# Attention query tiles are visited in a permuted order, and the residual scaling before the second layer norm moves to the scalar engine with a shorter combine

A Trainium2 kernel in raw Bass, reviewed for correctness before it was run.

## The reference

~~~python
import math
import jax, jax.numpy as jnp
from jax import lax
import numpy as np
D_MODEL = 1024
BATCH = 1
SEQ = 512
DEPTH = 2
CHUNK = 64
Q_BLOCK = 128
DSA_Q_BLOCK = 64
ROPE_THETA = 10000.0
HEAD_DIM = 64
LN_EPS = 1e-5
DIFF_HEADS = 4
DIFF_V_DIM = 2 * HEAD_DIM
DSA_HEADS = 8
IDX_HEADS = 4
DSA_TOPK_MAX = 256
IDX_W_SCALE = (IDX_HEADS * HEAD_DIM) ** -0.5
FOX_HEADS = 8
N_BRANCH = 3
BRANCH_WIDTH = 512
N_EXPERTS = 32
N_GROUPS = 4
EXPERTS_PER_GROUP = N_EXPERTS // N_GROUPS
TOP_K = 2
D_EXPERT = 512
MOE_BLOCK = 128
DEEPNORM_ALPHA = (2 * DEPTH) ** 0.25
DEEPNORM_BETA = (8 * DEPTH) ** -0.25
DIFF_QK_WIDTH = DIFF_HEADS * 2 * HEAD_DIM
DIFF_V_WIDTH = DIFF_HEADS * DIFF_V_DIM
DSA_WIDTH = DSA_HEADS * HEAD_DIM
IDX_Q_WIDTH = IDX_HEADS * HEAD_DIM
FOX_WIDTH = FOX_HEADS * HEAD_DIM
IN_SPLITS = (DIFF_QK_WIDTH, DIFF_QK_WIDTH, DIFF_V_WIDTH,
             DSA_WIDTH, DSA_WIDTH, DSA_WIDTH,
             IDX_Q_WIDTH, HEAD_DIM, IDX_HEADS,
             FOX_WIDTH, FOX_WIDTH, FOX_WIDTH, FOX_HEADS,
             N_BRANCH * D_MODEL)
IN_WIDTH = sum(IN_SPLITS)
kernel_name = 'hybrid_diff_dsa_fox_grouped_moe'
def layer_norm(x, g, b):
    xf = x.astype(jnp.float32)
    mu = jnp.mean(xf, axis=-1, keepdims=True)
    var = jnp.mean(jnp.square(xf - mu), axis=-1, keepdims=True)
    return ((xf - mu) * lax.rsqrt(var + LN_EPS) * g + b).astype(x.dtype)
def rms_norm(x, g):
    xf = x.astype(jnp.float32)
    y = xf * lax.rsqrt(jnp.mean(jnp.square(xf), axis=-1, keepdims=True) + LN_EPS)
    return (y * g).astype(x.dtype)
def rope_tables(positions, dim, dtype):
    inv = ROPE_THETA ** (-jnp.arange(0, dim, 2, dtype=jnp.float32) / dim)
    ang = positions.astype(jnp.float32)[..., None] * inv
    return jnp.cos(ang).astype(dtype), jnp.sin(ang).astype(dtype)
def apply_rope(x, cos, sin):
    shp = cos.shape[:2] + (1,) * (x.ndim - 3) + cos.shape[-1:]
    c, s = cos.reshape(shp), sin.reshape(shp)
    half = x.shape[-1] // 2
    x1, x2 = x[..., :half], x[..., half:]
    return jnp.concatenate([x1 * c - x2 * s, x2 * c + x1 * s], axis=-1)
def to_blocks(x, size):
    B, S = x.shape[:2]
    return jnp.moveaxis(x.reshape((B, S // size, size) + x.shape[2:]), 1, 0)
def from_blocks(x):
    x = jnp.moveaxis(x, 0, 1)
    return x.reshape((x.shape[0], x.shape[1] * x.shape[2]) + x.shape[3:])
def chunk_visible(qpos, kpos):
    return kpos[None, :] < (qpos[:, None] // CHUNK + 1) * CHUNK
def diff_attention(q, k, v, lam, norm_g, lam_init):
    B, S = q.shape[:2]
    nb = S // Q_BLOCK
    scale = HEAD_DIM ** -0.5
    kpos = jnp.arange(S)
    def block(args):
        qb, i = args
        vis = chunk_visible(i * Q_BLOCK + jnp.arange(Q_BLOCK), kpos)
        sc = jnp.einsum('bqhmd,bkhmd->bhmqk', qb, k).astype(jnp.float32) * scale
        p = jax.nn.softmax(jnp.where(vis, sc, -jnp.inf), axis=-1)
        a = p[:, :, 0] - lam * p[:, :, 1]
        return jnp.einsum('bhqk,bkhd->bqhd', a.astype(v.dtype), v)
    o = from_blocks(lax.map(block, (to_blocks(q, Q_BLOCK), jnp.arange(nb))))
    o = rms_norm(o, norm_g) * (1.0 - lam_init)
    return o.reshape(B, S, DIFF_V_WIDTH)
def dsa_attention(q, k, v, iq, ik, iw):
    B, S = q.shape[:2]
    topk = min(DSA_TOPK_MAX, S // 4)
    nb = S // DSA_Q_BLOCK
    scale = HEAD_DIM ** -0.5
    kpos = jnp.arange(S)
    gather = jax.vmap(lambda t, idx: t[idx])
    def block(args):
        qb, iqb, iwb, i = args
        vis = chunk_visible(i * DSA_Q_BLOCK + jnp.arange(DSA_Q_BLOCK), kpos)
        logits = jnp.einsum('bqhd,bkd->bqhk', iqb, ik).astype(jnp.float32)
        score = jnp.einsum('bqh,bqhk->bqk', iwb.astype(jnp.float32), jax.nn.relu(logits))
        score = jnp.where(vis, score, -jnp.inf)
        top_val, top_idx = lax.top_k(score, topk)
        valid = jnp.isfinite(top_val)
        kg = gather(k, top_idx)
        vg = gather(v, top_idx)
        sc = jnp.einsum('bqhd,bqkhd->bhqk', qb, kg).astype(jnp.float32) * scale
        p = jax.nn.softmax(jnp.where(valid[:, None], sc, -jnp.inf), axis=-1)
        return jnp.einsum('bhqk,bqkhd->bqhd', p.astype(v.dtype), vg)
    o = lax.map(block, (to_blocks(q, DSA_Q_BLOCK), to_blocks(iq, DSA_Q_BLOCK),
                        to_blocks(iw, DSA_Q_BLOCK), jnp.arange(nb)))
    return from_blocks(o).reshape(B, S, DSA_WIDTH)
def forgetting_attention(q, k, v, log_f):
    B, S = q.shape[:2]
    nb = S // Q_BLOCK
    scale = HEAD_DIM ** -0.5
    kpos = jnp.arange(S)
    c = lax.cumsum(log_f, axis=1)
    cT = jnp.transpose(c, (0, 2, 1))
    def block(args):
        qb, cqb, i = args
        qpos = i * Q_BLOCK + jnp.arange(Q_BLOCK)
        causal = kpos[None, :] <= qpos[:, None]
        sc = jnp.einsum('bqhd,bkhd->bhqk', qb, k).astype(jnp.float32) * scale
        sc = sc + jnp.transpose(cqb, (0, 2, 1))[..., None] - cT[:, :, None, :]
        p = jax.nn.softmax(jnp.where(causal, sc, -jnp.inf), axis=-1)
        return jnp.einsum('bhqk,bkhd->bqhd', p.astype(v.dtype), v)
    o = lax.map(block, (to_blocks(q, Q_BLOCK), to_blocks(c, Q_BLOCK), jnp.arange(nb)))
    return from_blocks(o).reshape(B, S, FOX_WIDTH)
def hybrid_mixer(x, cos, sin, w_in, b_forget, diff_lam, diff_norm_g, w_br, w_o, lam_init):
    B, S, D = x.shape
    z = x @ w_in
    split_at = np.cumsum(IN_SPLITS)[:-1].tolist()
    dq, dk, dv, sq, sk, sv, iq, ik, iw, fq, fk, fv, ff, g = jnp.split(z, split_at, axis=-1)
    dq = apply_rope(dq.reshape(B, S, DIFF_HEADS, 2, HEAD_DIM), cos, sin)
    dk = apply_rope(dk.reshape(B, S, DIFF_HEADS, 2, HEAD_DIM), cos, sin)
    lamf = diff_lam.astype(jnp.float32)
    lam = (jnp.exp(jnp.sum(lamf[0] * lamf[1])) - jnp.exp(jnp.sum(lamf[2] * lamf[3]))
           + lam_init)
    o_diff = diff_attention(dq, dk, dv.reshape(B, S, DIFF_HEADS, DIFF_V_DIM),
                            lam, diff_norm_g, lam_init)
    sq = apply_rope(sq.reshape(B, S, DSA_HEADS, HEAD_DIM), cos, sin)
    sk = apply_rope(sk.reshape(B, S, DSA_HEADS, HEAD_DIM), cos, sin)
    iq = apply_rope(iq.reshape(B, S, IDX_HEADS, HEAD_DIM), cos, sin)
    ik = apply_rope(ik, cos, sin)
    o_dsa = dsa_attention(sq, sk, sv.reshape(B, S, DSA_HEADS, HEAD_DIM),
                          iq, ik, iw * IDX_W_SCALE)
    log_f = jax.nn.log_sigmoid(ff.astype(jnp.float32) + b_forget)
    o_fox = forgetting_attention(fq.reshape(B, S, FOX_HEADS, HEAD_DIM),
                                 fk.reshape(B, S, FOX_HEADS, HEAD_DIM),
                                 fv.reshape(B, S, FOX_HEADS, HEAD_DIM), log_f)
    gates = jax.nn.sigmoid(g.astype(jnp.float32)).astype(x.dtype).reshape(B, S, N_BRANCH, D)
    y = (gates[:, :, 0] * (o_diff @ w_br[0])
         + gates[:, :, 1] * (o_dsa @ w_br[1])
         + gates[:, :, 2] * (o_fox @ w_br[2]))
    return y @ w_o
def grouped_moe(x, w_router, b_router, w_gate, w_up, w_down):
    B, S, D = x.shape
    T = B * S
    A = T * TOP_K
    xt = x.reshape(T, D)
    aff = jax.nn.sigmoid((xt @ w_router).astype(jnp.float32))
    sel = (aff + b_router.astype(jnp.float32)).reshape(T, N_GROUPS, EXPERTS_PER_GROUP)
    grp_score = jnp.sum(lax.top_k(sel, 2)[0], axis=-1)
    g_idx = jnp.argmax(grp_score, axis=-1).astype(jnp.int32)
    in_grp = jnp.take_along_axis(sel, g_idx[:, None, None], axis=1)[:, 0]
    _, loc = lax.top_k(in_grp, TOP_K)
    e_idx = g_idx[:, None] * EXPERTS_PER_GROUP + loc
    wts = jnp.take_along_axis(aff, e_idx, axis=1)
    wts = wts / jnp.sum(wts, axis=-1, keepdims=True)
    flat_e = e_idx.reshape(A)
    order = jnp.argsort(flat_e)
    e_sorted = flat_e[order]
    tok_sorted = order // TOP_K
    w_sorted = wts.reshape(A)[order]
    counts = jnp.bincount(flat_e, length=N_EXPERTS)
    padded = (counts + MOE_BLOCK - 1) // MOE_BLOCK * MOE_BLOCK
    pad_end = jnp.cumsum(padded)
    pad_start = pad_end - padded
    start = jnp.cumsum(counts) - counts
    dest = pad_start[e_sorted] + jnp.arange(A) - start[e_sorted]
    R = -(-A // MOE_BLOCK) * MOE_BLOCK + N_EXPERTS * MOE_BLOCK
    nblk = R // MOE_BLOCK
    row_tok = jnp.full((R,), T, dtype=tok_sorted.dtype).at[dest].set(tok_sorted)
    x_rows = jnp.concatenate([xt, jnp.zeros((1, D), xt.dtype)], axis=0)[row_tok]
    x_rows = x_rows.reshape(nblk, MOE_BLOCK, D)
    blk_e = jnp.minimum(jnp.searchsorted(pad_end, jnp.arange(nblk) * MOE_BLOCK, side='right'),
                        N_EXPERTS - 1)
    def expert_block(args):
        xb, e = args
        h = jax.nn.silu(xb @ w_gate[e]) * (xb @ w_up[e])
        return h @ w_down[e]
    y_rows = lax.map(expert_block, (x_rows, blk_e)).reshape(R, D)
    y = y_rows[dest] * w_sorted[:, None].astype(x.dtype)
    return jnp.zeros((T, D), x.dtype).at[tok_sorted].add(y).reshape(B, S, D)
def setup_inputs(seed: int = 0) -> dict:
    key = jax.random.key(seed)
    ks = jax.random.split(key, 20)
    def nrm(k, shape, scale):
        return jax.random.normal(k, shape, jnp.float32) * scale
    x = nrm(ks[0], (BATCH, SEQ, D_MODEL), 1.0)
    offset = jax.random.randint(ks[1], (BATCH, 1), 0, SEQ, dtype=jnp.int32)
    positions = offset + jnp.arange(SEQ, dtype=jnp.int32)[None, :]
    return {
        'x': x,
        'positions': positions,
        'ln_in_g': 1.0 + nrm(ks[2], (D_MODEL,), 0.02),
        'ln_in_b': nrm(ks[3], (D_MODEL,), 0.02),
        'w_in': nrm(ks[4], (DEPTH, D_MODEL, IN_WIDTH), D_MODEL ** -0.5),
        'b_forget': 3.0 + nrm(ks[5], (DEPTH, FOX_HEADS), 0.5),
        'diff_lam': nrm(ks[6], (DEPTH, 4, HEAD_DIM), 0.1),
        'diff_norm_g': 1.0 + nrm(ks[7], (DEPTH, DIFF_V_DIM), 0.02),
        'w_br': nrm(ks[8], (DEPTH, N_BRANCH, BRANCH_WIDTH, D_MODEL),
                    BRANCH_WIDTH ** -0.5 * DEEPNORM_BETA),
        'w_o': nrm(ks[9], (DEPTH, D_MODEL, D_MODEL), D_MODEL ** -0.5 * DEEPNORM_BETA),
        'ln1_g': 1.0 + nrm(ks[10], (DEPTH, D_MODEL), 0.02),
        'ln1_b': nrm(ks[11], (DEPTH, D_MODEL), 0.02),
        'w_router': nrm(ks[12], (D_MODEL, N_EXPERTS), D_MODEL ** -0.5),
        'b_router': nrm(ks[13], (N_EXPERTS,), 0.01),
        'w_gate': nrm(ks[14], (DEPTH, N_EXPERTS, D_MODEL, D_EXPERT), D_MODEL ** -0.5),
        'w_up': nrm(ks[15], (DEPTH, N_EXPERTS, D_MODEL, D_EXPERT), D_MODEL ** -0.5),
        'w_down': nrm(ks[16], (DEPTH, N_EXPERTS, D_EXPERT, D_MODEL),
                      D_EXPERT ** -0.5 * DEEPNORM_BETA),
        'ln2_g': 1.0 + nrm(ks[17], (DEPTH, D_MODEL), 0.02),
        'ln2_b': nrm(ks[18], (DEPTH, D_MODEL), 0.02),
    }
def reference(x, positions, ln_in_g, ln_in_b, w_in, b_forget, diff_lam, diff_norm_g,
              w_br, w_o, ln1_g, ln1_b, w_router, b_router, w_gate, w_up, w_down,
              ln2_g, ln2_b):
    cos, sin = rope_tables(positions, HEAD_DIM, x.dtype)
    h = layer_norm(x, ln_in_g, ln_in_b)
    for l in range(DEPTH):
        lam_init = 0.8 - 0.6 * math.exp(-0.3 * l)
        m = hybrid_mixer(h, cos, sin, w_in[l], b_forget[l], diff_lam[l], diff_norm_g[l],
                         w_br[l], w_o[l], lam_init)
        h = layer_norm(DEEPNORM_ALPHA * h + m, ln1_g[l], ln1_b[l])
        f = grouped_moe(h, w_router, b_router, w_gate[l], w_up[l], w_down[l])
        h = layer_norm(DEEPNORM_ALPHA * h + f, ln2_g[l], ln2_b[l])
    return h
_drawn_inputs = setup_inputs
def setup_inputs(seed=0):
    import zlib
    import numpy as np
    out = dict(_drawn_inputs(seed))
    spreads = {}
    factors = {'diff_norm_g': 3.552}
    for name, (base, spread) in spreads.items():
        noise = np.random.default_rng([zlib.crc32(name.encode()), seed]).standard_normal(out[name].shape)
        drawn = base * np.exp(spread * noise) if base else spread * noise
        out[name] = __import__('jax').numpy.asarray(drawn.astype(out[name].dtype))
    for name, factor in factors.items():
        out[name] = (out[name] * factor).astype(out[name].dtype)
    return out
~~~

## The kernel before

This version passed the check below.

Parts that the change does not touch are left out, as marked.

~~~python
import math
from contextlib import ExitStack
import numpy as np
import concourse.bass as bass
from concourse import mybir
ALU = mybir.AluOpType
ACT = mybir.ActivationFunctionType
AX = mybir.AxisListType
F32 = mybir.dt.float32
BF16 = mybir.dt.bfloat16
I32 = mybir.dt.int32
F32R = mybir.dt.float32r
U32 = mybir.dt.uint32
P = 128
T = 512
NT = T // P
D = 1024
KD = D // P
DEPTH = 2
HD = 64
CHUNK = 64
EPS = 1e-5
ALPHA = (2 * DEPTH) ** 0.25
SCALE = HD ** -0.5
NEG = -1e30
TAKEN = -3e38
TOPK = 128
NEXP = 32
NGRP = 4
EPG = NEXP // NGRP
DE = 512
FE = DE // P
BW = 512
KB = BW // P
IDX_H = 4
W_IN = 8012
COL = dict(dq=0, dk=512, dv=1024, sq=1536, sk=2048, sv=2560, iq=3072, ik=3328, iw=3392,
           fq=3396, fk=3908, fv=4420, ff=4932, g=4940)
BRANCHES = ("f", "d", "s")
WBR = dict(d=0, s=1, f=2)
PAIRS = 4
NSTEP = PAIRS * NT
CAP = 80
NOV = (2 * T - 1) // CAP
OVQ = (T - 1) // CAP
NBLK = NEXP + NOV
EPT = 4
NTURN = NEXP // EPT
RING = 4
PIECE = 4096
CROWS = 72
UNIT = PIECE // 4
MAGIC = 12582912.0
PI_LO = 3.1415925
C1, C2 = 6.28125, 0.0019350051879882812
# ... lines 56 to 102 left out
def trunk(nc, book, ins, out):
# ... lines 104 to 106 left out
    C = CAP
    x_rows = nc.dram_tensor("x_rows", [NBLK * C, D], F32).ap()
    y_rows = nc.dram_tensor("y_rows", [NBLK * C, D], F32).ap()
    with ExitStack() as ctx:
        def sb(name, shape, dt=F32):
            return ctx.enter_context(nc.sbuf_tensor(name, shape, dt))
        def signal(name, turns=NTURN):
            return Signal(book, name, ctx.enter_context(nc.semaphore(name)), turns)
        ps = ctx.enter_context(nc.psum_tensor("ps", [P, 8, 512], F32))
        bank = [Bank(book, b, ps[:, b, :], ctx.enter_context(nc.semaphore(f"bank{b}_full")),
                     ctx.enter_context(nc.semaphore(f"bank{b}_read"))) for b in range(8)]
# ... lines 118 to 177 left out
        RT = 14336
# ... lines 179 to 215 left out
        idle = ctx.enter_context(nc.semaphore("idle"))
# ... lines 217 to 245 left out
        ssq_ready = signal("ssq_ready")
        rms_ready = signal("rms_ready")
        y_ready = signal("y_ready")
        aff_ready = signal("aff_ready")
        hot_ready = signal("hot_ready")
        slot_ready = signal("slot_ready")
        scattered = signal("scattered")
        xin_land = [signal(f"xin_land{n}") for n in range(2)]
        y_stored = [signal(f"y_stored{n}") for n in range(2)]
        ysb_free = [signal(f"ysb_free{n}") for n in range(2)]
        got_land = [signal(f"got_land{t}") for t in range(NT)]
        got_used = signal("got_used")
        sched_ready = signal("sched_ready")
        over_w = signal("over_w")
        over_x = signal("over_x")
        over_t = signal("over_t")
        over_xT = signal("over_xT")
        over_gu = signal("over_gu")
        over_act = signal("over_act")
        over_h = signal("over_h")
        over_y = signal("over_y")
        over_ye = signal("over_ye")
        over_st = signal("over_st")
        pieces = ["idx"]
        for b in BRANCHES:
# ... lines 271 to 298 left out
            if key is None:
                eng.wait_ge(unit_used.sem, unit_used.at((name, q), l))
            else:
                b = book.where.get(key, 0)
                eng.wait_ge(bank[b].full.sem, bank[b].full.at(key, l))
        last_reader = {"wo0": ("m", NT - 1, 1), "wo1": ("m", NT - 1, 1)}
        for b in BRANCHES:
            last_reader[b + "br"] = ("br", b, KD - 1)
        def expert_slot(e, m):
            return (3 * e + m + 1) % RING
        def width(t):
            return (t + 1) * P
        def tok(t):
            return slice(t * P, (t + 1) * P)
        with nc.Block() as block:
            def over_load(sp, one, j, b):
                sp.wait_ge(over_y.sem, over_y.value("over", 0, 0, b))
                alone(sp)
                e = sp.value_load(sched[0:1, bass.ds(j + 1, 1)], min_val=0, max_val=NEXP - 1)
                for s, w in enumerate((w_gate, w_up, w_down)):
                    src = w[one, bass.ds(e, 1)].rearrange("o q (k p) c -> p (o q k) c", p=P)
                    sp.dma_start(cols(s, FE if s == 2 else KD), src).then_inc(over_w.sem, over_w.tick(by=16))
                sp.wait_ge(over_y.sem, over_y.value("over", 1, 0, b))
                alone(sp)
            def alone(eng):
# ... lines 324 to 341 left out
            def _(sp):
                book.scope = "pre"
                sp.dma_start(r1.bitcast(I32), positions[0].partition_broadcast(P)).then_inc(
                    pos_land.sem, pos_land.tick("all", 16))
                sp.dma_start(cf[:, :], c_f32).then_inc(pos_land.sem, pos_land.tick("all", 16))
                sp.dma_start(h[:, :, :], x[0].rearrange("(t p) d -> p t d", p=P)).then_inc(
                    x_land.sem, x_land.tick("all", 16))
                for src, dst in ((c_bf16, cb[:, :]),
# ... lines 350 to 352 left out
                                 (ln_in_b.partition_broadcast(P), ln_b)):
                    sp.dma_start(dst, src).then_inc(const_land.sem, const_land.tick("all", 16))
                count_blocks(sp)
                with sp.Fori(0, DEPTH) as l:
# ... lines 357 to 368 left out
                    for n, name in enumerate(pieces):
                        s = in_slot[name]
                        if n == RING:
                            sp.wait_ge(h_ready.sem, h_ready.start(l))
                            alone(sp)
                            for src, dst in (
# ... lines 375 to 379 left out
                                    (diff_norm_g[one, :].rearrange("o c -> (o c)").partition_broadcast(P), norm_g[:, :])):
                                sp.dma_start(dst, src).then_inc(small_land.sem, small_land.tick("all", 16))
                        if n >= RING:
                            released(pieces[n - RING])
# ... lines 384 to 420 left out
                    overflow(sp, l, lambda j, b: over_load(sp, one, j, b))
                    sp.wait_ge(got_used.sem, got_used.at(0, l))
                    alone(sp)
            @block.tensor
            def _(pe):
# ... lines 426 to 505 left out
                def forget_logits(l):
                    pe.wait_ge(small_land.sem, small_land.at("all", l))
                    b = turn["pj"] % 4
                    turn["pj"] += 1
# ... lines 510 to 515 left out
                def queries_keys_values(br, l):
# ... lines 517 to 526 left out
                    for q in range(4):
                        w = unit(name, q, l)
                        for t in range(NT):
# ... lines 530 to 532 left out
                            for k in range(2):
                                ins = split_product(bank[b].t, hT(2 * q + k, tok(t)), w(k), q + k == 0, q + k == 4)
                            if q == 3:
                                filled(ins, b, (name, t))
                        if q < 3:
                            ins.then_inc(unit_used.sem, unit_used.tick((name, q)))
                def attention(br, l):
                    if br == "f":
                        pe.wait_ge(cum_ready.sem, cum_ready.at("cum", l))
                        for t in range(NT):
                            for what in "qk":
                                in_sbuf(book.where[(br + what, t)], (br + what, t), l)
                    else:
                        pe.wait_ge(roped.sem, roped.at((br + "k", KB - 1), l))
                    if br == "s":
                        pe.wait_ge(keep_ready.sem, keep_ready.at("keep", l))
                    for t in range(NT):
                        in_sbuf(book.where[(br + "v", t)], (br + "v", t), l)
                    def scores(n):
                        p, t = divmod(n, NT)
                        W = width(t)
                        for j in range(2):
                            b = 2 * (n % 2) + j
                            rows = slice(HD * j, HD * j + HD)
                            free(b, l)
                            o = bank[b].t
                            part = br != "s" or t == 0
                            mm(o[:, 0:W], qT[rows, p, tok(t)], kT[rows, p, 0:W], start=True,
                               stop=part and br != "f")
                            if br == "f":
                                mm(o[:, 0:W], pick[:, 2 * p + j:2 * p + j + 1].to_broadcast([CROWS, P]), c_parts[:, 0:W], start=False, stop=True)
                            if not part:
                                ins = mm(o[:, 0:W], identb, keep[:, (t - 1) * T:(t - 1) * T + W], start=False,
                                         stop=True)
                            else:
                                ins = mm(o[:, t * P:W], identb, causal_mask if br == "f" else chunk_mask,
                                         start=False, stop=True, skip_group_check=True)
                            filled(ins, b, ("score", br, n, j))
                    def turn_probs(n):
                        t = n % NT
                        pe.wait_ge(p_ready.sem, p_ready.at((br, n), l))
                        for j in range(1 if br == "d" else 2):
                            b = 4 + (n % 2 if br == "d" else j)
                            free(b, l)
                            for k in range(t + 1):
                                ins = nc.tensor.transpose(bank[b].t[:, k * P:(k + 1) * P],
                                                          pbuf[:, n % 2, j, k * P:(k + 1) * P], ident)
                            filled(ins, b, ("pt", br, n, j))
                    def values(n):
                        p, t = divmod(n, NT)
                        b = 6 + n % 2
                        free(b, l)
                        if br == "d":
                            in_sbuf(4 + n % 2, ("pt", br, n, 0), l)
                            for k in range(t + 1):
                                ins = mm(bank[b].t[:, 0:P], ptb[:, n % 2, k * P:(k + 1) * P], v[:, k, tok(p)],
                                         start=(k == 0), stop=(k == t))
                        else:
                            for j in range(2):
                                in_sbuf(4 + j, ("pt", br, n, j), l)
                                for k in range(t + 1):
                                    ins = mm(bank[b].t[j * HD:(j + 1) * HD, 0:P],
                                             v[:, k, (2 * p + j) * HD:(2 * p + j + 1) * HD],
                                             ptb[:, n % 2, j * 512 + k * P:j * 512 + (k + 1) * P],
                                             start=(k == 0), stop=(k == t))
                        filled(ins, b, ("o", br, n))
# ... lines 599 to 723 left out
                book.scope = "pre"
                pe.wait_ge(const_land.sem, const_land.at("all"))
                transpose_h("ln0")
                pe.wait_ge(wr_ready.sem, wr_ready.at("wr"))
# ... lines 728 to 755 left out
            def _(act):
                rope_n = [0]
                split = [0]
                def filled(b, key, l=0, i=NTURN - 1):
                    act.wait_ge(bank[b].full.sem, bank[b].full.at(key, l, i))
                def in_sbuf(b, key, l=0, i=NTURN - 1):
                    act.wait_ge(bank[b].read, bank[b].full.at(key, l, i))
                def copy(dst, b, src, scale=1.0):
                    nc.scalar.activation(dst, src, ACT.Copy, scale=scale).then_inc(bank[b].read, 1)
                def take_hT(key, l=0):
                    for t in range(NT):
                        for half in range(2):
                            b = 2 * (t % 2) + half
                            filled(b, (key, t, half), l)
                            nc.scalar.activation(hT_hi[:, 4 * half:4 * half + 4, tok(t)], bank[b].t.rearrange(
                                "p (k c) -> p k c", c=P), ACT.Copy).then_inc(hT_hi_ready.sem,
                                                                            hT_hi_ready.tick((key, t, half)))
                def split_to(last, l):
                    while split[0] <= unit_no[last]:
                        name, q = units[split[0]]
                        s = in_slot[name]
                        act.wait_ge(land[s].sem, land[s].at(name, l))
                        if split[0] >= 2:
                            wait_unit_used(act, *units[split[0] - 2], l)
                        nc.scalar.activation(unit_part(w_hi, name, q), raw_unit(name, q), ACT.Copy).then_inc(
                            hi_ready.sem, hi_ready.tick((name, q)))
                        split[0] += 1
                def take_z(key, l, scale=1.0, after=None):
                    r = rope_n[0]
                    rope_n[0] += 1
                    b = book.where.get(key, 0)
                    filled(b, key, l)
                    if r >= 2:
                        act.wait_ge(roped.sem, roped.at(("n", r - 2), l))
                    copy(z[r % 2], b, bank[b].t, scale)
                def take_projections(br, l):
# ... lines 792 to 795 left out
                    for what in "qk":
                        for n in range(KB):
# ... lines 798 to 800 left out
                            if br == "f":
                                b = book.where.get(key, 0)
                                filled(b, key, l)
                                copy((qT if what == "q" else kT)[:, n, :], b, bank[b].t, sc)
                            else:
                                take_z(key, l, sc)
                    split_to((br + "v", 3), l)
                    for t in range(NT):
                        b = book.where.get((br + "v", t), 0)
                        filled(b, (br + "v", t), l)
                        copy(v[:, t, :], b, bank[b].t)
                    split_to((br + "g0", 1), l)
                def attention(br, l):
                    for n in range(NSTEP + 4):
                        if n < NSTEP:
                            W = width(n % NT)
                            act.wait_ge(max_ready.sem, max_ready.at((br, n), l))
                            if n >= 2:
                                for j in range(1 if br == "d" else 2):
                                    filled(4 + (n % 2 if br == "d" else j), ("pt", br, n - 2, j), l)
                            for j in range(2):
                                b = 2 * (n % 2) + j
                                nc.scalar.activation(pbuf[:, n % 2, j, 0:W], bank[b].t[:, 0:W], ACT.Exp,
                                                     bias=neg_max[n % 2][:, j:j + 1],
                                                     accum_out=psum_row[n % 2][:, j:j + 1]).then_inc(bank[b].read, 1)
                        if 2 <= n < NSTEP + 2:
                            m = n - 2
                            b = 4 + (m % 2 if br == "d" else 0)
                            filled(b, ("pt", br, m, 0), l)
                            if m >= 2:
                                filled(6 + m % 2, ("o", br, m - 2), l)
                            copy(ptb[:, m % 2, 0:width(m % NT)], b, bank[b].t[:, 0:width(m % NT)])
                        if 3 <= n < NSTEP + 3:
                            m = n - 3
                            b = 6 + m % 2
                            filled(b, ("o", br, m), l)
                            if br == "d":
                                nc.scalar.activation(bank[b].t[:, P:2 * P], bank[b].t[:, 0:P], ACT.Square,
                                                     accum_out=ssq[m % 2]).then_inc(ssq_ready.sem, ssq_ready.tick(m))
                            else:
                                copy(oT[:, m // NT, tok(m % NT)], b, bank[b].t[:, 0:P])
                        if br == "d" and n >= 4:
                            m = n - 4
                            b = 6 + m % 2
                            filled(b, ("on", m), l)
                            copy(oT[:, m // NT, tok(m % NT)], b, bank[b].t[:, 0:P])
                def gates(br, l):
                    first = unit_no[br + "g0", 0]
                    for c in range(KD):
                        b = c % 2
                        split_to(units[min(first + c + 1, len(units) - 1)], l)
                        filled(b, ("g", br, c), l)
                        if c >= 2:
                            in_sbuf(2 + b, ("br", br, c - 2), l)
                        nc.scalar.activation(gate[b], bank[b].t, ACT.Sigmoid).then_inc(bank[b].read, 1)
                    split_to(units[min(first + KD + 1, len(units) - 1)], l)
                book.scope = "pre"
                act.wait_ge(angle_ready.sem, angle_ready.at("angles"))
                nc.scalar.activation(sin, z[0], ACT.Sin).then_inc(act_seq.sem, act_seq.tick())
                nc.scalar.activation(cos, z[1], ACT.Sin).then_inc(act_seq.sem, act_seq.tick("trig"))
                take_hT("ln0")
                act.wait_ge(const_land.sem, const_land.at("all"))
                nc.scalar.activation(wr_hi[:, :, :], wr, ACT.Copy).then_inc(wr_hi_ready.sem, wr_hi_ready.tick("wr"))
                count_blocks(act)
                with act.Fori(0, DEPTH) as l:
                    book.scope = "layer"
                    rope_n[0] = 0
                    act.wait_ge(h_ready.sem, h_ready.start(l))
                    act.wait_ge(dve_seq.sem, dve_seq.at("trig"))
                    split[0] = 0
                    for n, key in enumerate(("iq0", "iq1", "ik")):
# ... lines 872 to 875 left out
                    for t in range(1, NT):
                        for hd in range(IDX_H):
                            filled(hd, ("logit", t, hd), l)
                            if m >= 2:
                                act.wait_ge(dve_seq.sem, dve_seq.at(("weighed", m - 2), l))
                            nc.scalar.activation(relu[m % 2][:, 0:width(t)], bank[hd].t[:, 0:width(t)],
                                                 ACT.Relu).then_inc(bank[hd].read, 1)
                            m += 1
                    act.wait_ge(lam_prod.sem, lam_prod.at("lam", l))
                    nc.scalar.activation(lamw[:, 4:6], lamw[:, 2:4], ACT.Exp).then_inc(lam_exp.sem, lam_exp.tick("lam"))
                    act.wait_ge(ffe_ready.sem, ffe_ready.at("ffe", l))
                    nc.scalar.activation(ffe, ffe, ACT.Exp).then_inc(act_seq.sem, act_seq.tick())
                    act.wait_ge(act_seq.sem, act_seq.now(l))
                    nc.scalar.activation(ffe, ffe, ACT.Ln, bias=1.0).then_inc(ffl_ready.sem, ffl_ready.tick("ffl"))
                    for br_ in BRANCHES:
                        take_projections(br_, l)
                        attention(br_, l)
                        gates(br_, l)
                    take_hT("ln1", l)
                    filled(4, "router", l)
                    nc.scalar.activation(aff, bank[4].t[:, 0:P].rearrange("p (t e) -> p t e", e=NEXP),
                                         ACT.Sigmoid).then_inc(bank[4].read, 1)
                    def rows(e, i=0):
                        n = e % 2
                        filled(0, ("x", e, 0), l, i)
                        copy(xT[n][:, 0:4, :], 0, bank[0].t[:, 0:4 * C].rearrange("p (k c) -> p k c", c=C))
                    rows(0)
                    with act.Fori(0, NTURN) as i:
                        book.scope = "pair"
                        def silu(e):
                            n = e % 2
                            b = 2 + 2 * n
                            filled(b, ("gu", e, 0), l, i)
                            nc.scalar.activation(act_g[n], bank[b].t[:, 0:FE * C].rearrange("p (k c) -> p k c", c=C),
                                                 ACT.Silu).then_inc(bank[b].read, 1)
                        def y_half(e):
                            n = e % 2
                            filled(6, ("y", e, 0), l, i)
                            if e < 2:
                                act.wait_ge(ysb_free[n].sem, ysb_free[n].start(l, i))
                            else:
                                act.wait_ge(y_stored[n].sem, y_stored[n].start(l, i) + 16)
                            copy(ysb[n][:, 0:512], 6, bank[6].t[0:C, :])
                        for e in range(EPT):
                            silu(e)
# ... lines 921 to 923 left out
                    def over_silu(j, b):
                        act.wait_ge(over_gu.sem, over_gu.value("over", 1, 0, b))
                        nc.scalar.activation(act_g[0], bank[2].t[:, 0:FE * C].rearrange("p (k c) -> p k c", c=C),
                                             ACT.Silu).then_inc(over_act.sem, over_act.tick())
# ... lines 928 to 930 left out
            def _(dve):
                V = nc.vector
                split = [0]
                def link(ins, l=0, i=NTURN - 1, key=None):
                    ins.then_inc(dve_seq.sem, dve_seq.tick(key))
                    dve.wait_ge(dve_seq.sem, dve_seq.now(l, i))
# ... lines 937 to 993 left out
                def index_scores(l):
                    m = 0
                    for t in range(1, NT):
                        W = width(t)
# ... lines 998 to 1008 left out
                def forget_sums(l):
                    b = book.where.get("ff", 0)
                    filled(b, "ff", l)
                    dve.wait_ge(small_land.sem, small_land.at("all", l))
                    V.tensor_scalar(ffx, bank[b].t[0:8, :], b_f[:, 0:1], None, ALU.add).then_inc(bank[b].read, 1)
                    in_sbuf(b, "ff", l)
# ... lines 1015 to 1021 left out
                    for part in range(3):
                        link(V.tensor_copy(c_part, rest), l)
                        if part < 2:
                            link(V.tensor_tensor(c_rest, rest, c_part, ALU.subtract), l)
                            rest = c_rest
                        V.tensor_copy(c_parts[32 * part:32 * part + 8, :], c_part).then_inc(
                            cum_ready.sem, cum_ready.tick("cum"))
                        dve.wait_ge(cum_ready.sem, cum_ready.now(l))
                def pick_keys(l, n, last):
                    for m in range(n, last):
                        t, r = 1 + m // (TOPK // 8), m % (TOPK // 8)
                        alone(dve)
                        link(V.max(top8, score[t]), l)
                        alone(dve)
                        link(V.match_replace(score[t], top8, score[t], TAKEN), l)
                        if r == TOPK // 8 - 1:
                            V.tensor_scalar(keep[:, (t - 1) * T:(t - 1) * T + width(t)], score[t], 0.5 * TAKEN, NEG,
                                            ALU.is_gt, ALU.mult).then_inc(keep_ready.sem, keep_ready.tick("keep"))
                def lambdas(l):
                    dve.wait_ge(lam_exp.sem, lam_exp.at("lam", l))
                    link(V.tensor_tensor(lamw[:, 6:7], lamw[:, 5:6], lamw[:, 4:5], ALU.subtract), l)
                    V.tensor_tensor(neg_lam, lamw[:, 6:7], laminit[:, 0:1], ALU.subtract).then_inc(
                        dve_seq.sem, dve_seq.tick())
                    link(V.tensor_scalar(norm_g[:, :], norm_g[:, :], laminit[:, 1:2], None, ALU.mult), l)
                def attention(br, l):
                    def row_max(n):
                        W = width(n % NT)
                        b = 2 * (n % 2)
                        filled(b, ("score", br, n, 0), l)
                        filled(b + 1, ("score", br, n, 1), l)
                        V.tensor_reduce(neg_max[n % 2], ps[:, b:b + 2, 0:W], AX.X, ALU.max, negate=True).then_inc(
                            max_ready.sem, max_ready.tick((br, n)))
                    def normalise(n):
                        W = width(n % NT)
                        b = 2 * (n % 2)
                        r = rcp[n % 2]
                        pb = [pbuf[:, n % 2, j, 0:W] for j in range(2)]
                        in_sbuf(b, ("score", br, n, 0), l)
                        in_sbuf(b + 1, ("score", br, n, 1), l)
                        link(V.reciprocal(r, psum_row[n % 2]), l)
                        if br == "d":
                            link(V.tensor_tensor(rcl[n % 2], r[:, 1:2], neg_lam, ALU.mult), l)
                            link(V.tensor_scalar(pb[1], pb[1], rcl[n % 2], None, ALU.mult), l)
                            V.scalar_tensor_tensor(pb[0], pb[0], r[:, 0:1], pb[1], ALU.mult, ALU.add).then_inc(
                                p_ready.sem, p_ready.tick((br, n)))
                        else:
                            for j in range(2):
                                V.tensor_scalar(pb[j], pb[j], r[:, j:j + 1], None, ALU.mult).then_inc(
                                    p_ready.sem, p_ready.tick((br, n)))
                    def take_probs(n):
                        W = width(n % NT)
                        filled(5, ("pt", br, n, 1), l)
                        if n >= 2:
                            filled(6 + n % 2, ("o", br, n - 2), l)
                        V.tensor_copy(ptb[:, n % 2, 512:512 + W], bank[5].t[:, 0:W]).then_inc(bank[5].read, 1)
                    def head_norm(n):
                        b = 6 + n % 2
                        dve.wait_ge(rms_ready.sem, rms_ready.at(n, l))
                        filled(b, ("o", br, n), l)
                        V.scalar_tensor_tensor(onorm[n % 2], bank[b].t[:, 0:P], rms[n % 2], norm_g[:, :], ALU.mult,
                                               ALU.mult).then_inc(bank[b].read, 1)
                    for n in range(NSTEP + 3):
                        if n < NSTEP:
# ... lines 1085 to 1091 left out
                def gated_sum(br, l):
                    if br == BRANCHES[0]:
                        dve.wait_ge(zero_land.sem, zero_land.at("all"))
                    first = unit_no[br + "g0", 0]
                    for c in range(KD):
# ... lines 1097 to 1110 left out
                def mixer_rows(l):
                    def source(t):
                        for half in range(2):
                            b = 4 + (2 * t + half) % 4
                            filled(b, ("m", t, half), l)
                            hh = h[:, t, half * 512:(half + 1) * 512]
                            V.scalar_tensor_tensor(hh, hh, ALPHA, bank[b].t, ALU.mult, ALU.add).then_inc(
                                bank[b].read, 1)
                            in_sbuf(b, ("m", t, half), l)
                    return source
                def route(l):
                    L = lambda ins: link(ins, l)
# ... lines 1123 to 1204 left out
                    L(V.scalar_tensor_tensor(slotf, quo, -float(C), rank, ALU.mult, ALU.add))
                    L(V.scalar_tensor_tensor(slotf, r8a, float(C), slotf, ALU.mult, ALU.add))
                    V.tensor_copy(slot_keep[:, :, :], slotf).then_inc(slot_ready.sem, slot_ready.tick("slot"))
                    for j in range(NOV):
                        N(V.tensor_scalar(ovt[:, j, :], cum[0:1, :], float(j), None, ALU.is_le))
                    dve.wait_ge(dve_seq.sem, dve_seq.now(l))
                    L(V.tensor_reduce(schedf[:, 1:1 + NOV], ovt, AX.X, ALU.add))
                    L(V.tensor_scalar(schedf[:, 1:1 + NOV], schedf[:, 1:1 + NOV], float(NEXP - 1), None, ALU.min))
                    L(V.tensor_copy(schedf[:, 0:1], cum[0:1, NEXP - 1:NEXP]))
                    V.tensor_copy(sched[:, :], schedf).then_inc(sched_ready.sem, sched_ready.tick("sched"))
                def combine(l):
                    def source(t):
                        n = t
                        dve.wait_ge(got_land[t].sem, got_land[t].at(t, l))
                        link(V.tensor_scalar(got[n][1], got[n][1], wts_keep[:, 1, t:t + 1], None, ALU.mult), l)
                        link(V.scalar_tensor_tensor(got[n][0], got[n][0], wts_keep[:, 0, t:t + 1], got[n][1],
                                                    ALU.mult, ALU.add), l)
                        V.scalar_tensor_tensor(h[:, t, :], h[:, t, :], ALPHA, got[n][0], ALU.mult, ALU.add).then_inc(
                            got_used.sem, got_used.tick(t))
                        dve.wait_ge(got_used.sem, got_used.now(l))
                    return source
                book.scope = "pre"
                dve.wait_ge(pos_land.sem, pos_land.at("all"))
                link(V.tensor_copy(z[0], r1.bitcast(I32)))
                link(V.tensor_scalar(z[0], z[0], inv_freq, None, ALU.mult))
                link(V.tensor_scalar(r2, z[0], 1 / (2 * math.pi), MAGIC, ALU.mult, ALU.add))
                link(V.tensor_scalar(r2, r2, MAGIC, None, ALU.subtract))
                for c in (C1, C2, C3):
                    link(V.scalar_tensor_tensor(z[0], r2, -c, z[0], ALU.mult, ALU.add))
                link(V.tensor_scalar(z[1], z[0], math.pi / 2, None, ALU.add))
                link(V.tensor_scalar(r2, z[1], math.pi, -2 * math.pi, ALU.is_gt, ALU.mult))
                link(V.tensor_tensor(z[1], z[1], r2, ALU.add))
                link(V.tensor_scalar(z[1], z[1], -PI_LO, PI_LO, ALU.max, ALU.min))
                V.tensor_scalar(z[0], z[0], -PI_LO, PI_LO, ALU.max, ALU.min).then_inc(
                    angle_ready.sem, angle_ready.tick("angles"))
                dve.wait_ge(x_land.sem, x_land.at("all"))
                dve.wait_ge(const_land.sem, const_land.at("all"))
                layer_norm("ln0", 0, lambda t: None)
                dve.wait_ge(wr_hi_ready.sem, wr_hi_ready.at("wr"))
                V.tensor_tensor(wr_lo[:, :, :], wr, wr_hi[:, :, :].bitcast(F32), ALU.subtract).then_inc(
                    wr_ready.sem, wr_ready.tick("wr"))
                dve.wait_ge(act_seq.sem, act_seq.at("trig"))
                link(V.tensor_scalar(sin, sin, sign_half, None, ALU.mult), key="trig")
                dve.wait_ge(pool_seq.sem, pool_seq.at("zeros"))
                count_blocks(dve)
                with dve.Fori(0, DEPTH) as l:
# ... lines 1251 to 1261 left out
                    index_scores(l)
                    dve.wait_ge(small_land.sem, small_land.at("all", l))
                    pairs = lamv[:, :, :].rearrange("p (a b) d -> p a b d", b=2)
                    link(V.tensor_tensor(pairs[:, :, 0, :], pairs[:, :, 0, :], pairs[:, :, 1, :], ALU.mult), l)
# ... lines 1266 to 1330 left out
            def _(pool):
                G = nc.gpsimd
# ... lines 1333 to 1353 left out
                alone(pool)
                pool.wait_ge(const_land.sem, const_land.at("all"))
                alone(pool)
                inverse_roots("ln0")
# ... lines 1358 to 1370 left out
                with pool.Fori(0, DEPTH) as l:
# ... lines 1372 to 1389 left out
                    norm_params("ln2", ln2_g, ln2_b, l)
                    pool.wait_ge(zero_land.sem, zero_land.at("all"))
                    alone(pool)
                    pool.wait_ge(slot_ready.sem, slot_ready.at("slot", l))
                    alone(pool)
                    for k in range(2):
                        for t in range(NT):
                            pool.indirect_dma_start(
                                out=x_rows, out_offset=bass.IndirectOffsetOnAxis(ap=slot_keep[:, k, t:t + 1], axis=0),
                                in_=h[:, t, :], in_offset=None).then_inc(scattered.sem, scattered.tick("all", 16))
                    pool.wait_ge(scattered.sem, scattered.at("all", l))
                    alone(pool)
                    load_rows(l, 0, slice(0, C))
# ... lines 1403 to 1452 left out
                for t in range(NT):
                    pool.wait_ge(h_ready.sem, h_ready.at(("ln2", t), DEPTH - 1))
                    alone(pool)
                    pool.dma_start(out[0, tok(t), :], h[:, t, :]).then_inc(out_land.sem, out_land.tick(by=16))
                pool.wait_ge(out_land.sem, out_land.now())
                alone(pool)
_INS = ['x', 'positions', 'ln_in_g', 'ln_in_b', 'w_in', 'b_forget', 'diff_lam', 'diff_norm_g', 'w_br', 'w_o', 'ln1_g',
        'ln1_b', 'w_router', 'b_router', 'w_gate', 'w_up', 'w_down', 'ln2_g', 'ln2_b']
def constants():
# ... lines 1462 to 1465 left out
    e = np.tile(np.arange(NEXP, dtype=np.float32), (P, 1))
# ... lines 1467 to 1480 left out
def kernel(**inputs):
# ... lines 1482 to 1486 left out
    while True:
        nc = bacc.Bacc("TRN2", target_bir_lowering=False, num_devices=1)
        args = [nc.dram_tensor(k, a.shape, mybir.dt.from_np(a.dtype), kind="ExternalInput").ap()
                for k, a in arrays.items()]
        out = nc.dram_tensor("out", (1, T, D), F32, kind="ExternalOutput").ap()
# ... lines 1492 to 1497 left out
~~~

## The change

Within each head pair the four query tiles are visited as 0, 3, 1, 2 instead of 0, 1, 2, 3, so that wide and narrow score tiles alternate in the two-deep pipeline. The residual `h` is multiplied by ALPHA once on ScalarE while the experts run, after the scatter to `x_rows` has finished reading it. The combine then needs two fused multiply-adds per token tile on VectorE, accumulating straight into `h`, instead of three instructions.

~~~diff
--- before.py
+++ after.py
@@ -39,8 +39,9 @@
 BRANCHES = ("f", "d", "s")
 WBR = dict(d=0, s=1, f=2)
 PAIRS = 4
 NSTEP = PAIRS * NT
+Q_ORDER = (0, 3, 1, 2)
 CAP = 80
 NOV = (2 * T - 1) // CAP
 OVQ = (T - 1) // CAP
 NBLK = NEXP + NOV
@@ -254,8 +255,9 @@
         y_stored = [signal(f"y_stored{n}") for n in range(2)]
         ysb_free = [signal(f"ysb_free{n}") for n in range(2)]
         got_land = [signal(f"got_land{t}") for t in range(NT)]
         got_used = signal("got_used")
+        h_scaled = signal("h_scaled")
         sched_ready = signal("sched_ready")
         over_w = signal("over_w")
         over_x = signal("over_x")
         over_t = signal("over_t")
@@ -307,8 +309,10 @@
         def expert_slot(e, m):
             return (3 * e + m + 1) % RING
         def width(t):
             return (t + 1) * P
+        def tile_of(n):
+            return Q_ORDER[n % NT]
         def tok(t):
             return slice(t * P, (t + 1) * P)
         with nc.Block() as block:
             def over_load(sp, one, j, b):
@@ -548,9 +552,9 @@
                         pe.wait_ge(keep_ready.sem, keep_ready.at("keep", l))
                     for t in range(NT):
                         in_sbuf(book.where[(br + "v", t)], (br + "v", t), l)
                     def scores(n):
-                        p, t = divmod(n, NT)
+                        p, t = n // NT, tile_of(n)
                         W = width(t)
                         for j in range(2):
                             b = 2 * (n % 2) + j
                             rows = slice(HD * j, HD * j + HD)
@@ -568,9 +572,9 @@
                                 ins = mm(o[:, t * P:W], identb, causal_mask if br == "f" else chunk_mask,
                                          start=False, stop=True, skip_group_check=True)
                             filled(ins, b, ("score", br, n, j))
                     def turn_probs(n):
-                        t = n % NT
+                        t = tile_of(n)
                         pe.wait_ge(p_ready.sem, p_ready.at((br, n), l))
                         for j in range(1 if br == "d" else 2):
                             b = 4 + (n % 2 if br == "d" else j)
                             free(b, l)
@@ -578,9 +582,9 @@
                                 ins = nc.tensor.transpose(bank[b].t[:, k * P:(k + 1) * P],
                                                           pbuf[:, n % 2, j, k * P:(k + 1) * P], ident)
                             filled(ins, b, ("pt", br, n, j))
                     def values(n):
-                        p, t = divmod(n, NT)
+                        p, t = n // NT, tile_of(n)
                         b = 6 + n % 2
                         free(b, l)
                         if br == "d":
                             in_sbuf(4 + n % 2, ("pt", br, n, 0), l)
@@ -812,9 +816,9 @@
                     split_to((br + "g0", 1), l)
                 def attention(br, l):
                     for n in range(NSTEP + 4):
                         if n < NSTEP:
-                            W = width(n % NT)
+                            W = width(tile_of(n))
                             act.wait_ge(max_ready.sem, max_ready.at((br, n), l))
                             if n >= 2:
                                 for j in range(1 if br == "d" else 2):
                                     filled(4 + (n % 2 if br == "d" else j), ("pt", br, n - 2, j), l)
@@ -828,23 +832,23 @@
                             b = 4 + (m % 2 if br == "d" else 0)
                             filled(b, ("pt", br, m, 0), l)
                             if m >= 2:
                                 filled(6 + m % 2, ("o", br, m - 2), l)
-                            copy(ptb[:, m % 2, 0:width(m % NT)], b, bank[b].t[:, 0:width(m % NT)])
+                            copy(ptb[:, m % 2, 0:width(tile_of(m))], b, bank[b].t[:, 0:width(tile_of(m))])
                         if 3 <= n < NSTEP + 3:
                             m = n - 3
                             b = 6 + m % 2
                             filled(b, ("o", br, m), l)
                             if br == "d":
                                 nc.scalar.activation(bank[b].t[:, P:2 * P], bank[b].t[:, 0:P], ACT.Square,
                                                      accum_out=ssq[m % 2]).then_inc(ssq_ready.sem, ssq_ready.tick(m))
                             else:
-                                copy(oT[:, m // NT, tok(m % NT)], b, bank[b].t[:, 0:P])
+                                copy(oT[:, m // NT, tok(tile_of(m))], b, bank[b].t[:, 0:P])
                         if br == "d" and n >= 4:
                             m = n - 4
                             b = 6 + m % 2
                             filled(b, ("on", m), l)
-                            copy(oT[:, m // NT, tok(m % NT)], b, bank[b].t[:, 0:P])
+                            copy(oT[:, m // NT, tok(tile_of(m))], b, bank[b].t[:, 0:P])
                 def gates(br, l):
                     first = unit_no[br + "g0", 0]
                     for c in range(KD):
                         b = c % 2
@@ -899,8 +903,11 @@
                         n = e % 2
                         filled(0, ("x", e, 0), l, i)
                         copy(xT[n][:, 0:4, :], 0, bank[0].t[:, 0:4 * C].rearrange("p (k c) -> p k c", c=C))
                     rows(0)
+                    act.wait_ge(scattered.sem, scattered.at("all", l))
+                    nc.scalar.activation(h[:, :, :], h[:, :, :], ACT.Copy, scale=ALPHA).then_inc(
+                        h_scaled.sem, h_scaled.tick("h"))
                     with act.Fori(0, NTURN) as i:
                         book.scope = "pair"
                         def silu(e):
                             n = e % 2
@@ -1044,16 +1051,16 @@
                         dve_seq.sem, dve_seq.tick())
                     link(V.tensor_scalar(norm_g[:, :], norm_g[:, :], laminit[:, 1:2], None, ALU.mult), l)
                 def attention(br, l):
                     def row_max(n):
-                        W = width(n % NT)
+                        W = width(tile_of(n))
                         b = 2 * (n % 2)
                         filled(b, ("score", br, n, 0), l)
                         filled(b + 1, ("score", br, n, 1), l)
                         V.tensor_reduce(neg_max[n % 2], ps[:, b:b + 2, 0:W], AX.X, ALU.max, negate=True).then_inc(
                             max_ready.sem, max_ready.tick((br, n)))
                     def normalise(n):
-                        W = width(n % NT)
+                        W = width(tile_of(n))
                         b = 2 * (n % 2)
                         r = rcp[n % 2]
                         pb = [pbuf[:, n % 2, j, 0:W] for j in range(2)]
                         in_sbuf(b, ("score", br, n, 0), l)
@@ -1068,9 +1075,9 @@
                             for j in range(2):
                                 V.tensor_scalar(pb[j], pb[j], r[:, j:j + 1], None, ALU.mult).then_inc(
                                     p_ready.sem, p_ready.tick((br, n)))
                     def take_probs(n):
-                        W = width(n % NT)
+                        W = width(tile_of(n))
                         filled(5, ("pt", br, n, 1), l)
                         if n >= 2:
                             filled(6 + n % 2, ("o", br, n - 2), l)
                         V.tensor_copy(ptb[:, n % 2, 512:512 + W], bank[5].t[:, 0:W]).then_inc(bank[5].read, 1)
@@ -1213,15 +1220,14 @@
                     L(V.tensor_copy(schedf[:, 0:1], cum[0:1, NEXP - 1:NEXP]))
                     V.tensor_copy(sched[:, :], schedf).then_inc(sched_ready.sem, sched_ready.tick("sched"))
                 def combine(l):
                     def source(t):
-                        n = t
+                        dve.wait_ge(h_scaled.sem, h_scaled.at("h", l))
                         dve.wait_ge(got_land[t].sem, got_land[t].at(t, l))
-                        link(V.tensor_scalar(got[n][1], got[n][1], wts_keep[:, 1, t:t + 1], None, ALU.mult), l)
-                        link(V.scalar_tensor_tensor(got[n][0], got[n][0], wts_keep[:, 0, t:t + 1], got[n][1],
+                        link(V.scalar_tensor_tensor(h[:, t, :], got[t][0], wts_keep[:, 0, t:t + 1], h[:, t, :],
                                                     ALU.mult, ALU.add), l)
-                        V.scalar_tensor_tensor(h[:, t, :], h[:, t, :], ALPHA, got[n][0], ALU.mult, ALU.add).then_inc(
-                            got_used.sem, got_used.tick(t))
+                        V.scalar_tensor_tensor(h[:, t, :], got[t][1], wts_keep[:, 1, t:t + 1], h[:, t, :],
+                                               ALU.mult, ALU.add).then_inc(got_used.sem, got_used.tick(t))
                         dve.wait_ge(got_used.sem, got_used.now(l))
                     return source
                 book.scope = "pre"
                 dve.wait_ge(pos_land.sem, pos_land.at("all"))
~~~

## The check

The check is the build for the chip, then a run in the instruction-level simulator with its race detector on. The run must end, and the outputs must be finite and agree with the reference within bounds. The ways it can end:

A. it passes
B. a data race: two accesses to the same memory (SBUF, PSUM or DRAM) that nothing orders, a PSUM bank conflict among them
C. a semaphore race: a wait that different increments can meet, or an increment or clear that is not ordered with a wait and can change what the wait sees
D. deadlock or hang: instructions wait on each other for ever, whether the build finds the cycle, the simulator stops, or the run times out
E. NaN or inf turns up in an output or on the way
F. wrong values: finite, but they differ from the reference by more than the check allows
G. a read of memory that was never written or still holds another tile's data, or an access out of bounds
H. the build refuses the kernel: no space, an operand or instruction that the hardware rules do not allow, or a check of the builder such as low-precision accumulation
I. the chip stops the program with an error

## The review, before the run

**`h` is now rewritten in the middle of a layer (riskiest).** ACT runs `nc.scalar.activation(h[:, :, :], h[:, :, :], ACT.Copy, scale=ALPHA)`. Every other user of `h` must be ordered against it.

- The eight indirect DMAs that scatter `h[:, t, :]` tick `scattered` by 16 each under the key "all". That is 128 per layer. ACT waits on `scattered.at("all", l)`, the same full count the pool uses before `load_rows`, so no DMA is still reading.
- The PE transposes of `h` for "ln1" precede the scaling. `take_hT("ln1", l)` on ACT waits for each of the eight fills `(key, t, half)`, and ACT is in order.
- The DVE writes of ln1 come before those transposes. After that the router and the hi/lo split work from PSUM and `hT`, not `h`.
- The shown expert rows, overflow blocks included, come from `x_rows` (sized `NBLK * C`), so no shown code needs an unscaled `h` later.
- The combine waits on `h_scaled.at("h", l)` before touching `h`. There is one tick per layer, issued while `book.scope` is still "layer", before the `Fori` that sets "pair". The expected values are 1 and 2.

**Deadlock.** `rows(0)` already waits for expert 0's transposed rows. Those exist only after `scattered` is complete, so the new ACT wait adds no cycle. DVE waits for an ACT instruction issued before the expert loop.

**Semaphore reuse.** The next layer's scatter needs `slot_ready`, hence `aff`, which ACT produces after its earlier `scattered` wait. No later increment can stand in for this layer's. One more semaphore should fit.

**Combine arithmetic and hazards.** `h` becomes ALPHA·h, then `+ w0·got0`, then `+ w1·got1`, which matches the reference apart from fp32 rounding order. The first instruction goes through `link`, so the second reads a finished `h`. The second is followed by `dve.wait_ge(got_used.sem, got_used.now(l))` before the layer norm reads the tile.

`got_used.tick(t)` still fires after both halves of `got[t]` have been read: the first read is linked and the second carries the tick. SP's `got_used.at(0, l)` therefore keeps its meaning. Shapes and the `[P, 1]` weight operands match the old instructions.

**Query order.** `Q_ORDER` is a permutation of 0 to 3. Buffer parity (`n % 2`), banks, signal keys and the head pair `n // NT` still follow n. Only width, token columns and mask use the tile.

- PE `scores`, `turn_probs` and `values` use `tile_of`. So do ACT's exp, `ptb` copy and both `oT` copies, and DVE's `row_max`, `normalise` and `take_probs`.
- `head_norm`, `ssq`, `rms` and "on" carry no tile index.
- Example n=1: t=3, W=512 in scores, row max, exp, normalise, four transposes, `ptb` copy and four value products, landing in `oT[:, 0, 384:512]`. Then n=2: t=1, W=256 in the other parity.
- A narrow step after a wide one in the same slot reads only `0:W`. The old order already had that at pair boundaries.
- `keep` for t=3 is now needed at n=1. PE waits on `keep_ready.at("keep", l)` before any "s" score. Repeated keys resolve to the last tick, as `pos_land` "all" does.
- K, Q and V waits cover all tiles before the first score. A pair still completes at step 4p+3, so a consumer of `oT` waiting on a pair's last step sees all four tiles.
- `pbuf` reuse waits for `pt` n−2, `ptb` reuse for `o` n−2, and score banks for the exp reads. None of these depends on width.

**Numerics.** ScalarE's Copy with an immediate scale is an fp32 multiply, already used for the q scaling. The rounding change is about 1e-7, so a changed top-k or routing choice in layer 2 is improbable.

**Least trust:** the in-place scaling of `h`, because some reader of `h` could sit in code not shown. Every user in the shown code is ordered against it.

Chances: A 0.92, B 0.03, C 0.01, D 0.01, E 0.005, F 0.015, G 0.003, H 0.005, I 0.002.

Forecast: A.

## The result

The version passed the check.

## Which parts matter

Each of these was run through the same check:

- the change without its part at lines 903 to 1048 (from `with act.Fori(0, NTURN) as i:`) of the kernel before: gave wrong values ("output 0 (1, 512, 1024): relative error 1.097e-01 (under 2e-2 is asked for); farthest at (0, 152, 630): 0.22151470184326172 for 1.3684277534484863")
- the change without its part at lines 1055 to 1223 (from `W = width(n % NT)`) of the kernel before: read memory that it had not written, or went out of bounds ("RuntimeError: Attempt to read data for sbuf tensor scr (id: 28) accessed memory that's partially uninitialized")

## Why

The rewritten kernel passed the check, race detector included. Two places carried the risk: the in-place scaling of `h`, and the tile number that three engines must agree on.

**Scaling `h` after the scatter.** The eight scatters read `h[:, t, :]` and tick `scattered` by 16 each, 128 per layer. ACT waits on `act.wait_ge(scattered.sem, scattered.at("all", l))`, the same value that the pool waits for before `load_rows`. So `x_rows` holds unscaled rows before the multiply starts. The PE transposes for "ln1" are earlier, because `take_hT("ln1", l)` waits on ACT for each of their fills. The `scattered` wait states this order openly, but `rows(0)` just before it already waits for expert 0's transposed rows, which the pool loads after the same count as far as the shown lines go. The wait may therefore be redundant; a version without it was not run.

**The combine.** `h_scaled.tick("h")` comes once per layer and `dve.wait_ge(h_scaled.sem, h_scaled.at("h", l))` meets it. The three terms are then ALPHA·h, w0·got0 and w1·got1. The first add goes through `link`, so the second reads a finished tile. `got_used.tick(t)` sits on the last reader of `got[t]`, as before.

**The first left-out run.** It took away the ACT wait, the multiply and its tick, and also put `width(n % NT)` back in `row_max`. It ended with a relative error of 1.097e-01.

The row maximum is probably not the main cause. `neg_max` enters both the exponentials and their row sum, so a wrong but moderate shift cancels in softmax. With n=1 the old width is 256 while the tile is 512 wide; at n=2 and n=3 the old width is wider than the tile and takes in columns left in the bank by earlier work. Either changes the shift only. A missing ALPHA of about 1.414 does not cancel, because it changes the weight of the residual against the expert sum. Neither half was run alone. The run also reached its end although DVE's wait had lost its only shown tick. How `Signal` values a key that is never ticked is in lines left out.

**The tile order.** Layout follows `tile_of(n)` while slot, bank and semaphore key follow n. Over one pair, n = 0, 1, 2, 3 gives tiles 0, 3, 1, 2 and widths 128, 512, 256, 384. Slot 0 of `pbuf` therefore gets at most 256 columns and slot 1 gets 512 and 384. Every reader must use the same width as the exponential that filled the slot.

**The second left-out run.** It put the old widths back in `normalise` and `take_probs`, along with the old combine. At n=2 ACT writes `pbuf[:, 0, j, 0:256]`, but the old `normalise` reads `width(2)` = 384 columns. Slot 0 had received only 128 at n=0, so columns 256 to 383 were not filled by any exponential. The message is "sbuf tensor scr (id: 28) accessed memory that's partially uninitialized"; whether `pbuf` lies in `scr`, and whether earlier writes had already covered these columns, is in lines left out. The old `take_probs` at n=1 would also fill only 256 of the 512 columns of the second half of `ptb` that `values` reads, and the message does not say which buffer was meant. The old combine would have multiplied `h` by ALPHA a second time, but the run stopped too early to show it.

**Not settled.** The runs do not show whether the `h_scaled` wait is strictly needed: ACT issues the multiply before the expert copies that feed `got_land`, so other waits may already order it (not run). Nor do they show whether the new order is faster.

## On a chip

The pass says nothing about the time gained: by the Trainium skill's "ScalarE: Activation LUTs", an ACTIVATE with immediate scale and bias takes about 186 ns + 0.833 ns per element, so scaling 4096 elements per partition adds roughly 3.6 µs to ScalarE per layer. Whether that hides behind the wait for the expert weights is supported by nothing shown.

## The review in hindsight

The forecast was right. The deciding step was taking `h` reader by reader and tying the new ACT instruction to "the same full count the pool uses before `load_rows`"; the transposes, the combine and the next layer were then closed in turn. The other useful step was listing each `tile_of` site on PE, ACT and DVE, and the second left-out run shows that such a site matters.

One step was thinner than it could have been. "A narrow step after a wide one in the same slot reads only `0:W`" covers stale columns, but not the opposite case, in which a reader is wider than anything yet written to its slot. The new order gives slot 0 widths of 128 and 256 only, so a reader of that `pbuf` slot left at the old width, such as `normalise` at n=2, takes in columns that no exponential has filled. The site list did close that case, without naming it.

## What to carry to other kernels

When a loop's visiting order is permuted, separate what follows the step number (slot parity, banks, semaphore keys) from what follows the item (widths, masks, destinations), and check every reader and writer on every engine: here a part of the change left out made a read of unwritten memory. When one factor of a sum moves to another engine in place, check that the old factor is gone, that every reader of the unscaled value is finished, and that the new reader waits. Do not count on a hang to reveal a missing producer: the run without the scaling and its tick ended with wrong values.
